# A change to a kernel

A Trainium2 kernel in raw Bass. Each change is traced through the code before it is run; then its result is given, and at the end why.

## The inputs

From the reference program:

~~~python
D_MODEL = 1024
BATCH = 1
SEQ = 256
DEPTH = 4
DEC_BATCH = 8
DEC_SEQ = 16
PAST_LEN = 128
CHUNK = 64
N_META = 16
N_MIXERS = 3
N_A = (DEPTH + N_MIXERS - 1) // N_MIXERS
N_B = (DEPTH + N_MIXERS - 2) // N_MIXERS
N_C = DEPTH // N_MIXERS
N_HEADS = 16
N_KV_HEADS = 4
HEAD_DIM = D_MODEL // N_HEADS
GROUP = N_HEADS // N_KV_HEADS
IDX_HEADS = 8
IDX_DIM = 64
TOP_K_MAX = 256
Q_BLOCK = 128
NEG_INF = -1e30
N_BUCKETS = 32
MAX_DISTANCE = 128
D_RNN = D_MODEL
LRU_BLOCKS = 4
LRU_BLOCK = D_RNN // LRU_BLOCKS
CONV_B = 4
LRU_C = 8.0
CONV_C = 3
D_FF = -(-8 * D_MODEL // (3 * 256)) * 256
RMS_EPS = 1e-6
kernel_name = "hybrid_dsa_rglru_shortconv_stream_step"
~~~

The reference program's inputs, by name, type and shape:

~~~text
x_prompt: float32 [1, 256, 1024]
x_sample: float32 [8, 16, 1024]
cache_k: float32 [2, 8, 128, 4, 64]
cache_v: float32 [2, 8, 128, 4, 64]
cache_kidx: float32 [2, 8, 128, 64]
state_h: float32 [1, 8, 1024]
state_conv_b: float32 [1, 8, 3, 1024]
state_conv_c: float32 [1, 8, 2, 1024]
meta_tokens: float32 [16, 1024]
rel_bias: float32 [32, 16]
norm_mix: float32 [4, 1024]
norm_ffn: float32 [4, 1024]
norm_final: float32 [1024]
a_wq: float32 [2, 1024, 1024]
a_wk: float32 [2, 1024, 256]
a_wv: float32 [2, 1024, 256]
a_wo: float32 [2, 1024, 1024]
a_wiq: float32 [2, 1024, 512]
a_wik: float32 [2, 1024, 64]
a_wiw: float32 [2, 1024, 8]
b_wy: float32 [1, 1024, 1024]
b_by: float32 [1, 1024]
b_wx: float32 [1, 1024, 1024]
b_bx: float32 [1, 1024]
b_conv_w: float32 [1, 4, 1024]
b_conv_b: float32 [1, 1024]
b_wr: float32 [1, 4, 256, 256]
b_br: float32 [1, 1024]
b_wi: float32 [1, 4, 256, 256]
b_bi: float32 [1, 1024]
b_lam: float32 [1, 1024]
b_wo: float32 [1, 1024, 1024]
b_bo: float32 [1, 1024]
c_win: float32 [1, 1024, 3072]
c_conv_w: float32 [1, 3, 1024]
c_wo: float32 [1, 1024, 1024]
f_wg: float32 [4, 1024, 2816]
f_wu: float32 [4, 1024, 2816]
f_wd: float32 [4, 2816, 1024]
~~~

## The kernel

This version passes the check below. Parts that the changes do not touch are left out, as marked.

~~~python
from contextlib import ExitStack
import numpy as np
import concourse.bass as bass
from concourse import mybir
F32 = mybir.dt.float32
F32R = mybir.dt.float32r
BF16 = mybir.dt.bfloat16
ALU = mybir.AluOpType
ACT = mybir.ActivationFunctionType
D = 1024
CH = D // 128
META, SEQ = 16, 256
NP_TOK = META + SEQ
NB, NQ, PAST = 8, 16, 128
# ... lines 15 to 33 left out
RING = 4
# ... lines 35 to 44 left out
def rec_unit(kind, m):
    k = REC.index((kind, m))
    return k, sum(1 for kd, _ in REC[:k] if kd != "g")
# ... lines 48 to 54 left out
def bucket_runs():
    ends = BUCKET_FROM[1:] + [REL + 1]
    runs = []
    for b, (lo, hi) in enumerate(zip(BUCKET_FROM, ends)):
# ... lines 59 to 68 left out
def core_groups(a):
    groups = []
    for gp in range(2):
        for t, r0 in ((0, 0), (0, 2), (1, 0), (1, 2)) if gp == 0 else ((0, 0), (1, 0), (0, 2), (1, 2)):
            groups.append([("prompt", gp, (t, gi, r)) for r in (r0, r0 + 1) for gi in range(2)])
        for half in range(2):
            groups.append([("sample", gp, 4 * half + b) for b in range(4)])
        if a == 0:
            groups.append([("meta", gp, 0)])
    return groups
GROUPS = [core_groups(a) for a in range(2)]
ITEMS = [[it for g in GROUPS[a] for it in g] for a in range(2)]
N_IT = [len(i) for i in ITEMS]
IB = [0, N_IT[0]]
GROUP_OF = [[g for g, its in enumerate(GROUPS[a]) for _ in its] for a in range(2)]
LAST = [[max(n for n, h in enumerate(GROUP_OF[a]) if h == g) for g in range(len(GROUPS[a]))] for a in range(2)]
GB = [0, len(GROUPS[0])]
PROMPT = [[n for n, it in enumerate(ITEMS[a]) if it[0] == "prompt"] for a in range(2)]
PB = [0, len(PROMPT[0])]
def buffer_of(a, g):
    return (g - len(GROUPS[a]) // 2 * GROUPS[a][g][0][1]) % 2
def turn_uses(a):
    at, k = [], 0
    for its in GROUPS[a]:
        kind, _, what = its[0]
        for s in range(len(its)):
            if kind == "meta" or (kind == "prompt" and what[0]):
# ... lines 96 to 103 left out
def slot_of(a, n):
    g = GROUP_OF[a][n]
    return n - (LAST[a][g] - len(GROUPS[a][g]) + 1)
def fours(a, g):
    return sum(len(its) == 4 for its in GROUPS[a][:g])
def fourth(a, k):
    return [g for g, its in enumerate(GROUPS[a]) if len(its) == 4][k]
FB = [0, fours(0, len(GROUPS[0]))]
SLOT_COL = (0, 256, 128, 384)
def samples(a, g):
    return sum(its[0][0] == 'sample' for its in GROUPS[a][:g])
SB = [0, samples(0, len(GROUPS[0]))]
def out_groups(a):
    og, k = [], 0
    for gp in range(2):
        for its in GROUPS[a]:
# ... lines 120 to 122 left out
            if kind == "prompt":
# ... lines 124 to 131 left out
LAG_NORM, LAG_TURN, LAG_COPY, LAG_PV, LAG_HI, LAG_LO = 1, 3, 4, 5, 6, 7
WO_TAIL = 9
Q_LATE = 8
def dense_steps(a):
    half = N_IT[a] // 2
    steps = [[] for _ in range(N_IT[a] + LAG_PV + 1)]
    for b in range(32):
        steps[b * (half + Q_LATE) // 32].append((b // 8, b % 8))
    first, last = half + Q_LATE, N_IT[a] + LAG_PV - 1
    for b in range(32):
        n = first + b * (last - first + 1) // (32 - WO_TAIL) if b < 32 - WO_TAIL else last + 1
        steps[n].append((4 + b // 8, b % 8))
    return steps
DENSE = [dense_steps(a) for a in range(2)]
OPENING = (11, 18, 20, 22)
def step_of(a, k, b):
    return next(n for n, blocks in enumerate(DENSE[a]) if (k, b) in blocks)
def program(nc, w_all, x_t, params, consts, rel_t, st_b, st_h, st_c, ck_t, cki_t, cv,
            y_t, k_t, v_t, ki_t, h_o, cb_o, cc_o):
    ctx = ExitStack()
    with ctx:
        cursor = [nc.sbuf_base if not callable(nc.sbuf_base) else nc.sbuf_base()]
        cursor[0] = (cursor[0] + 63) // 64 * 64
        def at(name, shape, dt, offset):
            return nc.alloc_sbuf_tensor_at(name, shape, dt, offset=offset)
# ... lines 157 to 171 left out
        def sem(name):
            return ctx.enter_context(nc.semaphore(name))
# ... lines 174 to 180 left out
        w_hi, w_lo = sb("w_hi", [128, RING, 1024], F32R), sb("w_lo", [128, RING, 1024], F32R)
# ... lines 182 to 214 left out
        R = Region(rh, hbytes)
# ... lines 216 to 226 left out
        few_t = at("few_t", [128, 512], F32, R.at + 4096)
        assert R.at + 6144 <= R.end
        ki_s = R.sb("ki_s", [128, NB, KEYS_S])
        R = Region(rb, buf_bytes)
# ... lines 231 to 234 left out
        NR = 4
# ... lines 236 to 244 left out
        R = Region(rtemp, 4 * T * 4)
        NL = 5
# ... lines 247 to 252 left out
        R = Region(rh, hbytes)
# ... lines 254 to 262 left out
        R = Region(rh, hbytes)
# ... lines 264 to 268 left out
        bank = [ctx.enter_context(nc.psum_tensor(f"bank{n}", [128, 512], F32)) for n in range(8)]
# ... lines 270 to 282 left out
        silu_ready = sem("silu_ready")
        hid_ready = sem("hid_ready")
        hid_hi = sem("hid_hi")
        in_x = [sem(f"in_x{n}") for n in range(CH // 2)]
        in_par, in_small, in_rel, in_cache = sem("in_par"), sem("in_small"), sem("in_rel"), sem("in_cache")
        in_bias = sem("in_bias")
        zeroed, ZEROED = sem("zeroed"), 6 + NL
        scores_copied = sem("scores_copied")
        half_done = sem("half_done")
        first_done = sem("first_done")
        set_up = sem("set_up")
        consts_made = sem("consts_made")
        pool_set = sem("pool_set")
        rel_out = sem("rel_out")
        step = sem("step")
        y_out = sem("y_out")
        out_sem = sem("out_sem")
        aux_done = sem("aux_done")
        aux_ready = sem("aux_ready")
        sc_done = sem("sc_done")
        relu_done = sem("relu_done")
        summed = sem("summed")
        wsum_done = sem("wsum_done")
        masks = sem("masks")
        vt_done, vt_ready = sem("vt_done"), sem("vt_ready")
        lg_done, lg_ready = sem("lg_done"), sem("lg_ready")
        ex_done, pn_ready, biased_ready = sem("ex_done"), sem("pn_ready"), sem("biased_ready")
        tr_done = sem("tr_done")
        pt_copied = sem("pt_copied")
        pv_done = sem("pv_done")
        first_hi, first_lo, in_second = sem("first_hi"), sem("first_lo"), sem("in_second")
        few_ready, v_spread, rinv_ready = sem("few_ready"), sem("v_spread"), sem("rinv_ready")
        few_spread, v_meta_ready = sem("few_spread"), sem("v_meta_ready")
        o_hi, o_ready = sem("o_hi"), sem("o_ready")
        conv_ready, conv_hi = sem("conv_ready"), sem("conv_hi")
        gelu_ready, xb_ready = sem("gelu_ready"), sem("xb_ready")
        rows_set, tap_ready = sem("rows_set"), sem("tap_ready")
        xc_fed = sem("xc_fed")
        gate_out = sem("gate_out")
        th_ready, decays = sem("th_ready"), sem("decays")
        q_ready, sqrt_ready = sem("q_ready"), sem("sqrt_ready")
        h0_ready, xs_ready = sem("h0_ready"), sem("xs_ready")
        tail, yh_ready, hy_hi = sem("tail"), sem("yh_ready"), sem("hy_hi")
        hist = sem("hist")
        gated = sem("gated")
        gained = sem("gained")
        sq_in, part_sq = sem("sq_in"), sem("part_sq")
        last_sq, front_sq, front_x, diag_ready = sem("last_sq"), sem("front_sq"), sem("front_x"), sem("diag_ready")
        rows_twice, row_copied, y_pool = sem("rows_twice"), sem("row_copied"), sem("y_pool")
        rows_out = sem("rows_out")
        y_ready = sem("y_ready")
        def width(item):
            kind, _, what = item
            return (KEYS_A, KEYS_B)[what[0]] if kind == "prompt" else KEYS_S if kind == "sample" else META
        def turned(item):
            kind, _, what = item
            if kind == "prompt":
                return [META, META + 128] if what[0] else [META]
            return [0]
        def dense_bank(a, k):
            return bank[(TILE0[LAYER_OF_A[a]] + 13 + k % 2) % 4]
        def logit_bank(a, n):
            return bank[(TILE0[LAYER_OF_A[a]] + 15 + n % 2) % 4]
        def few_upto(a, n):
            return 4 * FB[a] + sum(ITEMS[a][i][0] != "meta" for i in range(n + 1))
        def few_turned(a, g):
            kind, gp, what = GROUPS[a][g][0]
            t = pt[gp][buffer_of(a, g)]
            return t[:, 2, 384:512] if kind == "prompt" and what[0] else t[:, 1, 128:256]
        def uses_upto(a, g):
            return UB[a] + USE[a][LAST[a][g]][0] + 1
# ... lines 354 to 378 left out
        def out_views(a, g, dst):
            kind, gp, what = GROUPS[a][g][0]
            ps = bank[6 + OUT[a][g][0] % 2]
            rows = [slice(0, 64), slice(64, 128)]
            h = slice(4 * gp, 4 * gp + 4)
            if kind == "prompt":
                c = META + 128 * what[0]
                return [(ps[:, 0:512].rearrange("p (r q) -> p r q", r=4), dst[:, h, c:c + 128])]
            if kind == "sample":
                c = S0 + NQ * what
                return [(ps[rows[gi], :].rearrange("p (b1 b2 g r q) -> p g r b2 b1 q", b1=2, b2=2, g=2, r=4)[:, gi, :, b2],
                         dst[rows[gi], h, c:c + 64].rearrange("p r (b2 b1 q) -> p r b2 b1 q", b2=2, b1=2)[:, :, b2])
                        for gi in range(2) for b2 in range(2)]
            return [(ps[rows[gi], 64 * gi:64 * gi + 64].rearrange("p (r q) -> p r q", r=4), dst[rows[gi], h, 0:META])
                    for gi in range(2)]
        def backwards(v):
            n = v.shape[-1]
            return bass.AP(v.tensor, offset=v.offset + n - 1, ap=[list(v.ap[0]), [-1, n]])
        block = ctx.enter_context(nc.Block())
        @block.sync
        def _(sp):
            def load(i, u, k):
# ... lines 401 to 403 left out
                src = w_all[u] if i is None else w_all[bass.ds(i * k + u, 1)].rearrange("o p n -> (o p) n")
                sp.dma_start(raw[:, s, :], src).then_inc(raw_in[s], 16)
# ... lines 406 to 412 left out
            for dst, src in ((cst, consts), (stb, st_b), (sth, st_h), (stc, st_c)):
                sp.dma_start(dst[:], src).then_inc(in_small, 16)
# ... lines 415 to 422 left out
            def load_halves(w):
                for n in range(8):
# ... lines 425 to 427 left out
                    src = w_all[m:m + 2, :, c:c + 512].rearrange("o p n -> p o n")
                    sp.dma_start(raw[:, u % RING, :].rearrange("p (o n) -> p o n", o=2), src).then_inc(raw_in[u % RING], 16)
# ... lines 430 to 440 left out
        def _(pool):
            pool.memset(ones[:], 1.0).then_inc(pool_set, 1)
            pool.memset(eps_c[:], EPS).then_inc(pool_set, 1)
            def zeros_of_scores():
                for v in (w_blk, kiz, qi_blk):
                    pool.memset(v[:], 0.0).then_inc(zeroed, 1)
            def zeros_of_core():
                for v in (kz[:], q_blk[:]):
                    pool.memset(v, 0.0).then_inc(zeroed, 1)
            def load_core(a):
                pool.dma_start(bias_p[:], bass.AP(scratch.tensor, offset=RELW - 1 - (REL - META - 128) - (NP_TOK - 1),
                                                  ap=[[1, 128], [RELW, HEADS], [1, NP_TOK]])).then_inc(in_bias, 16)
                for pr in range(2):
                    pool.dma_start(bias_s[:, pr, :], bass.AP(scratch.tensor, offset=8 * pr * RELW + RELW - 1 - (REL - PAST) - (KEYS_S - 1),
                                   ap=[[RELW, 8], [1, NQ], [1, KEYS_S]])).then_inc(in_bias, 16)
                    pool.dma_start(bias_m[:, pr, :], bass.AP(scratch.tensor, offset=8 * pr * RELW + RELW - 1 - REL - (META - 1),
# ... lines 457 to 474 left out
            def histories(rows, first, step_, width, n):
                v = rows[:, :, first - width:first]
                return bass.AP(v.tensor, offset=v.offset, ap=[list(v.ap[0]), list(v.ap[1]), [step_, n], [1, width]])
            def rows_of_core(a):
                pool.wait_ge(in_bias, 96 * (a + 1))
                pool.wait_ge(vt_done, a + 1)
                pool.memset(few_t[:], 0.0).then_inc(zeroed, 1)
                def biased(j):
                    _, gp, (t, gi, r) = ITEMS[a][PROMPT[a][j]]
                    keys = width(ITEMS[a][PROMPT[a][j]])
# ... lines 485 to 489 left out
                def few_keys(n):
                    kind, gp, _ = ITEMS[a][n]
                    if kind == "meta":
                        return
                    f, s = fours(a, GROUP_OF[a][n]), slot_of(a, n)
                    if f >= 2:
                        pool.wait_ge(tr_done, UB[a] + USE[a][LAST[a][fourth(a, f - 2)]][0] + 1)
                    pool.wait_ge(rinv_ready, IB[a] + n + 1)
                    c = 0 if kind == "prompt" else PAST
# ... lines 499 to 559 left out
            for v in lg:
                pool.memset(v[:], 0.0).then_inc(zeroed, 1)
            for l in range(DEPTH):
                if l in LAYER_OF_A:
                    a = LAYER_OF_A.index(l)
                    if a:
# ... lines 566 to 570 left out
                        for v in lg:
                            pool.memset(v[:], 0.0).then_inc(zeroed, 1)
# ... lines 573 to 575 left out
                    for gi in range(2):
                        rows = slice(64 * gi, 64 * gi + 64)
                        pool.dma_start(k_t[a][rows, :, 0:NP_TOK], kz[rows, gi, :, :]).then_inc(out_sem, 16)
# ... lines 579 to 601 left out
        def _(pe):
            def unit(i, u, k, blocks, rhs, c0, ps, first, last, fed_from=None, cols=128, done=True, half=None, after=None):
# ... lines 604 to 610 left out
                for n, (b, kc) in enumerate(blocks):
# ... lines 612 to 615 left out
                    wh, wl = (w[:, s, b * 128:b * 128 + cols] for w in (w_hi, w_lo))
# ... lines 617 to 621 left out
                    elif half is not None and n == len(blocks) - 1:
# ... lines 623 to 658 left out
            def attention(l, a):
# ... lines 660 to 678 left out
                for n, c in enumerate((META, META + 128, S0)):
# ... lines 680 to 691 left out
                def score(k):
# ... lines 693 to 699 left out
                    elif k < 12:
# ... lines 701 to 703 left out
                    elif k % 2 == 0 and k < 28:
# ... lines 705 to 710 left out
                    elif k == 29:
# ... lines 712 to 719 left out
                def values_by_token():
# ... lines 721 to 723 left out
                    for n in range(5):
                        for ch in range(2):
                            col = 256 * (n % 2) + 128 * ch
                            if n < 2:
                                src = v_f[:, ch, META + 128 * n:META + 128 * n + 128]
                            else:
                                src = v_p[:, ch, 4 * (n - 2):4 * (n - 2) + 4, :].rearrange("p b k -> p (b k)")
                            mm = pe.transpose(bank[5 + n // 2][:, col:col + 128], src, ident)
# ... lines 732 to 740 left out
                def dense(k, b):
# ... lines 742 to 755 left out
                    wh, wl = (w[:, u % RING, 128 * b:128 * b + 128] for w in (w_hi, w_lo))
# ... lines 757 to 761 left out
                    elif k >= 4 and b == 3:
                        mm.then_inc(half_done, 1)
                def logits(n):
                    kind, gp, what = ITEMS[a][n]
                    keys = width(ITEMS[a][n])
# ... lines 767 to 771 left out
                    if kind == "prompt":
# ... lines 773 to 775 left out
                    elif kind == "sample":
# ... lines 777 to 785 left out
                def turn(n):
                    k, h, ends = USE[a][n]
                    g, s = GROUP_OF[a][n], slot_of(a, n)
                    if h == 0:
                        if k >= 2:
                            pe.wait_ge(pt_copied, UB[a] + k - 1)
# ... lines 792 to 796 left out
                    for i, c in enumerate(turned(ITEMS[a][n])):
# ... lines 798 to 800 left out
                        pe.wait_ge(few_ready, 4 * FB[a] + 4 * f + 4)
                        mm = pe.transpose(ps[:, 256:384], few[f % 2][:], ident)
                    if ends:
                        mm.then_inc(tr_done, 1)
                def values(g):
                    kind, gp, what = GROUPS[a][g][0]
                    p = pt[gp][buffer_of(a, g)]
                    og, ends = OUT[a][g]
                    pe.wait_ge(pt_copied, uses_upto(a, g))
                    if og >= 2:
                        pe.wait_ge(o_ready, OB[a] + og - 1)
                    ps = bank[6 + og % 2]
                    if kind == "prompt":
                        col = 128 * what[2]
                        for i in range(2 if what[0] else 1):
                            for gi in range(2):
                                v = 64 * (2 * gp + gi)
                                pe.matmul(ps[64 * gi:64 * gi + 64, col:col + 256], v_tok[:, i, v:v + 64],
                                          p[:, i, 256 * gi:256 * gi + 256], start=(i == 0), stop=False)
                        pe.wait_ge(v_meta_ready, a + 1)
                        for s in range(4):
                            gi, c = s % 2, col + 128 * (s // 2)
                            v = 64 * (2 * gp + gi)
                            mm = pe.matmul(ps[64 * gi:64 * gi + 64, c:c + 128], v_meta[:, s, v:v + 64], few_turned(a, g),
                                           start=False, stop=(s >= 2))
                    elif kind == "sample":
                        pe.wait_ge(in_bias, 96 * (a + 1))
                        for n, (_, _, b) in enumerate(GROUPS[a][g]):
                            for gi in range(2):
                                rows, v = slice(64 * gi, 64 * gi + 64), 64 * (2 * gp + gi)
                                cols = slice(SLOT_COL[n] + 64 * gi, SLOT_COL[n] + 64 * gi + 64)
                                pe.matmul(ps[rows, cols], v_c[:, b, v:v + 64], p[:, 0, cols], start=(n == 0), stop=False)
                        pe.wait_ge(few_spread, SB[a] + samples(a, g) + 1)
                        for gi in range(2):
                            rows, v = slice(64 * gi, 64 * gi + 64), 64 * (2 * gp + gi)
                            half = lambda t: t.rearrange("p (s g c) -> p g s c", s=4, g=2)[:, gi]
                            mm = pe.matmul(half(ps[rows, :]), v_tok[:, 2 + what // 4, v:v + 64], half(few_t[:]), start=False, stop=True)
                    else:
                        mm = pe.matmul(ps[:, 0:128], v_meta[0:META, 0, 128 * gp:128 * gp + 128], p[0:META, 0, 0:128],
                                       start=True, stop=True)
                    mm.then_inc(pv_done, 1)
                for n in range(N_IT[a] + LAG_PV + 1):
                    if n < N_IT[a]:
                        logits(n)
                    for k, b in DENSE[a][n]:
                        dense(k, b)
                    if 0 <= n - LAG_TURN < N_IT[a]:
                        turn(n - LAG_TURN)
                    for g, e in enumerate(LAST[a]):
                        if e + LAG_PV == n:
                            values(g)
                pe.wait_ge(o_ready, OB[a] + N_OUT[a])
                pe.wait_ge(lg_ready, IB[a] + N_IT[a])
                for m in range(8):
                    j, u = 25 + m, u0 + 21 + m // 2
                    pe.wait_ge(evacuated, t0 + (j - 1 if m < 2 else j - 3))
                    unit(None, u, 0, [(4 * (m % 2) + b, 4 + b) for b in range(4)], (b_hi, b_lo), c0, bank[(t0 + j) % 4],
                         True, True, done=(m % 2 == 1), half=(first_done if m % 2 == 0 else None))
            def recurrent(l):
                u0, t0, f = UNIT0[l], TILE0[l], FED[l]
                for k, (kind, m) in enumerate(REC):
                    if kind == "g":
                        pe.wait_ge(xc_fed, 2 * m + 2)
                        if not m:
                            pe.wait_ge(rstd_ready, 2 * l + 1)
# ... lines 866 to 886 left out
                u0, t0, f = UNIT0[l], TILE0[l], FED[l]
                project(l, u0, t0, 6, (a_hi, a_lo), 0, f["in"], 2 * l)
                project(l, u0 + 24, t0 + 24, 2, (b_hi, b_lo), 0, f["v"])
            pe.wait_ge(pool_set, 1)
            for _ in range(WARM_UP):
                pe.matmul(bank[7][:, 0:128], ones[:], ones[:], start=True, stop=True)
            attention(0, 0)
            ffn(0)
            recurrent(1)
            ffn(1)
            conv(2)
            ffn(2)
            attention(3, 1)
            ffn(3)
            tile_of = lambda v, c: v[:, META + 128 * c:META + 128 * c + 128]
            pe.wait_ge(acc_ready, acc_count(8, CH - 1))
            for c in range(3):
                pe.matmul(bank[4][:, 8 * c:8 * c + 8], tile_of(sqsum, c), ones[:, 0:8], start=(c == 0), stop=False)
            for _ in range(TAIL_BUSY):
                pe.matmul(bank[7][:, 0:128], ones[:], ones[:], start=True, stop=True)
            pe.wait_ge(front_sq, 1)
            for c in range(2):
                pe.matmul(bank[4][:, 8 * c:8 * c + 8], tile_of(gate_s, c), ones[:, 0:8], start=False, stop=False)
            pe.wait_ge(last_sq, 1)
            pe.matmul(bank[4][:, 16:24], tile_of(gate_s, 2), ones[:, 0:8], start=False, stop=True).then_inc(ss_done, 1)
            for _ in range(TAIL_BUSY):
                pe.matmul(bank[7][:, 0:128], ones[:], ones[:], start=True, stop=True)
            for c in range(3):
                pe.wait_ge(diag_ready, c + 1)
# ... lines 916 to 926 stand in the diff
            act.dma_start(x[:, 1, :], x_t[:, 1, :]).then_inc(in_second, 16)
            act.dma_start(x[:, 4:6, :], x_t[:, 4:6, :]).then_inc(in_x[2], 16)
            def split(i, k, u):
                if i is None and u >= NU:
                    return
                s = u % RING
                if u >= RING:
                    act.wait_ge(unit_used, aff(i, k, u - RING + 1))
                act.wait_ge(raw_in[s], aff(i, 4 * k, 16 * (u // RING + 1)))
                nc.scalar.activation(w_hi[:, s, :], raw[:, s, :], ACT.Copy).then_inc(hi_ready, 1)
            def normed(n, m, tile, dst, g):
                if tile is not None:
                    act.wait_ge(evacuated, tile + 1)
                nc.scalar.activation(dst[:, m, :], x[:, m, :], ACT.Copy, scale=par[:, g, m:m + 1]).then_inc(xhi, 1)
            tables = [-1]
            def table(func):
                tables[0] += 1
                nc.scalar.activation(warm[:, tables[0]:tables[0] + 1], ones[:, 0:1], func)
            def rms(n):
                if n == 0:
                    act.wait_ge(pool_set, 2)
                act.wait_ge(ss_done, n + 1)
                nc.scalar.activation(std[:], bank[4][:, 0:T], ACT.Sqrt, bias=eps_c[:], scale=1.0 / D).then_inc(std_ready, 1)
            def residual(l, u_end, tile, dst, g):
                table(ACT.Sqrt)
                for m in range(CH):
                    for u in range(u_end[m][0], u_end[m][1]):
                        split(None, 0, u + AHEAD)
                    if dst is not None:
                        normed(None, m, tile + m, dst, g)
                    elif g == P_NFIN:
# ... lines 958 to 961 left out
                        nc.scalar.activation(yg[:, m, :], x[:, m, :], ACT.Copy, scale=par[:, g, m:m + 1]).then_inc(gained, 1)
# ... lines 963 to 970 left out
            def ffn(l):
# ... lines 972 to 975 left out
                with act.Fori(0, FCH // 2) as i:
                    for j in range(2):
# ... lines 978 to 982 left out
                        dst = h_hi[:, bass.ds(i * 2 + j, 1), c0:T].rearrange("p o t -> p (o t)")
                        nc.scalar.activation(dst, hid_s[:, c0:T], ACT.Copy).then_inc(hid_hi, 1)
# ... lines 985 to 987 left out
            def attention(l, a):
# ... lines 989 to 993 left out
                def relu(r):
                    act.wait_ge(sc_done, 20 * a + r + 1)
                    src = bank[6 + r % 2]
# ... lines 997 to 1005 left out
                        keys = KEYS_S
                        dst = relu_s[r - 12][:]
                    nc.scalar.activation(dst, src[:, 0:keys], ACT.Relu).then_inc(relu_done, 1)
                for j, (lo, hi) in zip((5, 6, 7, 8), ((0, 8), (8, 14), (14, 18), (18, 20))):
                    split(None, 0, u0 + j + AHEAD)
                    for r in range(lo, hi):
                        relu(r)
                for j in (9, 10, 11, 12):
                    split(None, 0, u0 + j + AHEAD)
                    if j == 10 and a == 0:
                        act.wait_ge(set_up, 1)
                        nc.scalar.activation(small[:, 2, :], small[:, 1, :], ACT.Exp, scale=-1.0).then_inc(set_up, 1)
                def exp(n):
                    keys = width(ITEMS[a][n])
                    act.wait_ge(lg_ready, IB[a] + n + 1)
                    b8 = n % 8
                    nc.scalar.activation(lg[n % NL][:, 0:keys], lg[n % NL][:, 0:keys], ACT.Exp, bias=nmx[:, b8:b8 + 1],
                                         scale=-1.0, accum_out=esum[:, b8:b8 + 1]).then_inc(ex_done, 1)
                def copies(n):
                    k = USE[a][n][0]
                    kind, gp, what = ITEMS[a][n]
                    g, s = GROUP_OF[a][n], slot_of(a, n)
                    p, ps = pt[gp][buffer_of(a, g)], bank[4 + k % 2]
                    act.wait_ge(tr_done, UB[a] + k + 1)
                    if g >= 2:
                        act.wait_ge(pv_done, GB[a] + g - 1)
                    if gp and buffer_of(a, g):
                        act.wait_ge(unit_used, u0 + 17)
                    tiles = 3 if s == 3 else 2
# ... lines 1035 to 1043 stand in the diff
                    act.wait_ge(vt_ready, a + 1)
                    for s in range(4):
                        ins = nc.scalar.activation(v_meta[:, s, :], bank[6][:, 0:256], ACT.Copy,
                                                   scale=cst[:, C_BSEL + 2 * s:C_BSEL + 2 * s + 1])
                    ins.then_inc(v_meta_ready, 1)
                def high(g):
                    act.wait_ge(pv_done, GB[a] + g + 1)
                    if g < 2:
                        act.wait_ge(out_sem, 16 * OUTS[l])
                    for src, dst in out_views(a, g, b_hi):
                        ins = nc.scalar.activation(dst, src, ACT.Copy)
                    ins.then_inc(o_hi, 1)
                start = [step_of(a, k, 0) for k in range(8)]
                for n in range(N_IT[a] + LAG_HI):
                    if 0 <= n - LAG_COPY < N_IT[a] and USE[a][n - LAG_COPY][2]:
                        copies(n - LAG_COPY)
                    for g, e in enumerate(LAST[a]):
                        if e + LAG_HI == n and OUT[a][g][1]:
                            high(g)
                    if n < N_IT[a]:
                        exp(n)
                    if n == 2:
                        values_of_meta()
                    for k in range(8):
                        if start[k] == n:
                            split(None, 0, u0 + 13 + k + AHEAD)
                residual_pairs(u0 + 21, t0 + 25, a_hi, P_NFFN + l)
            def recurrent(l):
                u0, t0 = UNIT0[l], TILE0[l]
# ... lines 1073 to 1080 left out
                def high(m):
                    act.wait_ge(conv_ready, m + 1)
                    nc.scalar.activation(b_hi[:, m, :], xc[:, m, :], ACT.Copy).then_inc(conv_hi, 1)
                def gate(w):
                    act.wait_ge(unit_used, u0 + rec_unit("g", w)[0] + 1)
                    for half in range(2):
                        m = 2 * w + half
                        for g, dst in enumerate((a_r, ti)):
# ... lines 1089 to 1104 left out
                def merged_high(m):
                    act.wait_ge(yh_ready, m + 1)
                    nc.scalar.activation(b_hi[:, m, :], y_b[:, m, :], ACT.Copy).then_inc(hy_hi, 1)
# ... lines 1108 to 1124 left out
            def conv(l):
                u0, t0 = UNIT0[l], TILE0[l]
                rms(2 * l)
                for m in range(CH):
# ... lines 1129 to 1131 left out
                    nc.scalar.activation(b_hi[:, m, :], hid_s[:], ACT.Copy).then_inc(conv_hi, 1)
# ... lines 1133 to 1139 left out
            nc.scalar.activation(w_hi[:, 0, 0:512], raw[:, 0, 0:512], ACT.Copy).then_inc(first_hi, 1)
            act.wait_ge(in_second, 16)
            normed(None, 1, None, a_hi, P_NMIX)
            nc.scalar.activation(w_hi[:, 0, 512:1024], raw[:, 0, 512:1024], ACT.Copy).then_inc(hi_ready, 1)
# ... lines 1144 to 1162 left out
            nc.scalar.activation(silu_s[:, 0:T - META], bank[6][:, 0:T - META], ACT.Copy).then_inc(row_copied, 1)
# ... lines 1164 to 1169 left out
        def _(dve):
            steps = [0]
            def chain(ins):
                steps[0] += 1
                ins.then_inc(step, 1)
                dve.wait_ge(step, steps[0])
            def split(i, k, u):
# ... lines 1177 to 1180 left out
                nc.vector.tensor_tensor(w_lo[:, s, :], raw[:, s, :], w_hi[:, s, :].bitcast(F32), ALU.subtract).then_inc(lo_ready, 1)
# ... lines 1182 to 1191 left out
            def scaled(dst, ps, c0=0, rows=128, src=None):
                src = ps[0:rows, 0:T - c0] if src is None else src
                return nc.vector.tensor_tensor(dst, src, rstd[0:rows, c0:T], ALU.mult)
# ... lines 1195 to 1225 left out
            def ffn(l):
                u0, t0, c0 = UNIT0[l] + MIX[l], TILE0[l] + MIXT[l], C0[l]
                rms(2 * l + 1)
                with dve.Fori(0, FCH // 2) as i:
                    for j in range(2):
# ... lines 1231 to 1241 left out
                        m = bass.ds(i * 2 + j, 1)
# ... lines 1243 to 1247 left out
            def attention(l, a):
                u0, t0 = UNIT0[l], TILE0[l]
                c0 = C0[l]
                rows = [slice(0, 64), slice(64, 128)]
# ... lines 1252 to 1260 left out
                scaled(kiw[0:72, :], ps, rows=72).then_inc(evacuated, 1)
                def indexer_q(j):
                    ps = tile(1 + j)
                    if j == 0:
                        dve.wait_ge(zeroed, ZEROED * a + 3)
                    nc.vector.tensor_tensor(qi_t[:, j, :], ps[:, 0:SEQ], rstd[:, META:S0], ALU.mult)
                    for par_, p in enumerate(rows):
                        c = 64 * par_ + NQ * j
                        ins = nc.vector.tensor_tensor(qi_blk[p, :, c:c + NQ], streams(ps[p, SEQ:T - META]), streams(rstd[p, S0:T]), ALU.mult)
                    ins.then_inc(evacuated, 1)
# ... lines 1271 to 1273 left out
                for par_, p in enumerate(rows):
                    ins = nc.vector.tensor_copy(kiz[p, par_, :], kiw[0:64, 0:NP_TOK])
                ins.then_inc(aux_ready, 1)
                for par_ in range(2):
                    ins = nc.vector.tensor_tensor(
# ... lines 1279 to 1281 left out
                ins.then_inc(aux_ready, 1)
                nc.vector.tensor_copy(ki_s[0:64, :, PAST:KEYS_S], streams(kiw[0:64, S0:T]))
                nc.vector.tensor_copy(ki_s[64:128, :, PAST:KEYS_S], streams(kiw[0:64, S0:T])).then_inc(step, 1)
                steps[0] += 1
# ... lines 1286 to 1290 left out
                for odd in range(2):
                    ins = nc.vector.tensor_tensor(
# ... lines 1293 to 1295 left out
                ins.then_inc(aux_ready, 1)
# ... lines 1297 to 1299 left out
                def sums(r):
# ... lines 1301 to 1305 left out
                    for n, h in enumerate(heads):
                        src = relu_p[s % NR][:, keys * n:keys * n + keys]
                        if h == 0:
                            ins = nc.vector.tensor_scalar(w, src, w_tok[:, t, 0:1], None, ALU.mult)
                        else:
                            ins = nc.vector.scalar_tensor_tensor(out=w, in0=src, scalar=w_tok[:, t, h:h + 1], in1=w,
                                                                 op0=ALU.mult, op1=ALU.add)
                        if n < len(heads) - 1:
                            chain(ins)
                    ins.then_inc(summed, 1)
# ... lines 1316 to 1322 left out
                def mask_made(t):
                    nc.vector.tensor_scalar(mask[t][:], work[t][:], TAKEN, MASKED, ALU.not_equal, ALU.mult).then_inc(masks, 1)
                def keys_out(k):
                    ps = done(5 + k)
                    if k == 0:
                        dve.wait_ge(zeroed, ZEROED * a + 4)
                    if k < 2:
                        for gi, p in enumerate(rows):
                            nc.vector.tensor_tensor(kz[p, gi, k, :], ps[p, 0:S0], rstd[p, 0:S0], ALU.mult)
                        nc.vector.tensor_tensor(k_s[:, :, k, PAST:KEYS_S], streams(ps[:, S0:T]), streams(rstd[:, S0:T]),
                                                ALU.mult).then_inc(evacuated, 1)
                    else:
                        scaled(v_f[:, k - 2, :], ps).then_inc(evacuated, 1)
                def queries(dst, src, r):
                    return nc.vector.scalar_tensor_tensor(out=dst, in0=src, scalar=HD ** -0.5, in1=r, op0=ALU.mult, op1=ALU.mult)
                def queries_out(m, ps):
                    if m == 0:
                        dve.wait_ge(zeroed, ZEROED * a + 5)
                    gp, r = m // 4, m % 4
                    queries(q_t[:, m, :], ps[:, META - c0:S0 - c0], rstd[:, META:S0])
                    for gi, p in enumerate(rows):
                        c = 64 * gi + NQ * r
                        if not c0:
                            queries(q_blk[p, gp, NB, c:c + NQ], ps[p, 0:META], rstd[p, 0:META])
                        ins = queries(q_blk[p, gp, 0:NB, c:c + NQ], streams(ps[p, S0 - c0:T - c0]), streams(rstd[p, S0:T]))
                    ins.then_inc(evacuated, 1)
                def values_out():
                    dve.wait_ge(vt_done, a + 1)
# ... lines 1351 to 1366 stand in the diff
                    nc.vector.tensor_copy(v_p[:, :, 0:4, 0:META], v_f[:, :, 0:META].rearrange("p c (o q) -> p c o q", o=1)
                                          .to_broadcast([128, 2, 4, META])).then_inc(v_spread, 1)
                split(None, 0, u0 + 5 + AHEAD)
                for r in range(8):
                    sums(r)
                if a == 0:
                    constants()
                admitted(0)
                keys_out(0)
                split(None, 0, u0 + 6 + AHEAD)
                for r in range(8, 12):
                    sums(r)
                admitted(1)
                for _ in range(2):
                    take(0)
                keys_out(1)
                split(None, 0, u0 + 7 + AHEAD)
                for _ in range(4):
                    take(0)
                keys_out(2)
                split(None, 0, u0 + 8 + AHEAD)
                for _ in range(2):
                    take(0)
                mask_made(0)
                keys_out(3)
                spread()
                split(None, 0, u0 + 9 + AHEAD)
                for _ in range(3):
# ... lines 1395 to 1397 left out
                for _ in range(2):
# ... lines 1399 to 1406 left out
                for _ in range(2):
# ... lines 1408 to 1411 left out
                dve.wait_ge(zeroed, ZEROED * a + 5 + NL)
                def reduced(n):
                    kind, gp, what = ITEMS[a][n]
                    keys = width(ITEMS[a][n])
# ... lines 1416 to 1419 left out
                    if kind == "prompt":
# ... lines 1421 to 1423 left out
                        bias = bm[j % 3][:, 0:keys]
                    elif kind == "sample":
                        bias = backwards(bias_s[:, gp, :])
                    else:
                        bias = backwards(bias_m[:, gp, :])
                    nc.vector.tensor_tensor_reduce(lg[n % NL][:, 0:keys], logit_bank(a, n)[:, 0:keys], bias, -1.0, 3.0e38,
                                                   ALU.add, ALU.min, nmx[:, n % 8:n % 8 + 1]).then_inc(lg_ready, 1)
                def normalise(n):
                    kind, gp, what = ITEMS[a][n]
                    dve.wait_ge(ex_done, IB[a] + n + 1)
                    b8 = n % 8
                    nc.vector.reciprocal(rinv[:, b8:b8 + 1], esum[:, b8:b8 + 1]).then_inc(rinv_ready, 1)
                    dve.wait_ge(rinv_ready, IB[a] + n + 1)
                    row = lg[n % NL][:, META:width(ITEMS[a][n])] if kind == "prompt" else lg[n % NL][:, 0:PAST]
                    nc.vector.tensor_scalar(row, row, rinv[:, b8:b8 + 1], None, ALU.mult).then_inc(pn_ready, 1)
                def low(g):
                    dve.wait_ge(o_hi, OB[a] + OUT[a][g][0] + 1)
                    for (src, dst), (_, hi) in zip(out_views(a, g, b_lo), out_views(a, g, b_hi)):
                        ins = nc.vector.tensor_tensor(dst, src, hi.bitcast(F32), ALU.subtract)
                    ins.then_inc(o_ready, 1)
                def half_out(m):
                    if m % 2:
                        dve.wait_ge(unit_used, u0 + 17 + m // 2 + 1)
                    else:
                        dve.wait_ge(half_done, 4 * a + m // 2 + 1)
                    xm = x[:, m, c0:T]
                    nc.vector.tensor_tensor(xm, dense_bank(a, 4 + m)[:, 0:T - c0], xm, ALU.add).then_inc(evacuated, 1)
                start = [step_of(a, k, 0) for k in range(8)]
                ends = [step_of(a, k, 7) for k in range(4)] + [step_of(a, 4 + m // 2, 4 * (m % 2) + 3) for m in range(8)]
# ... lines 1453 to 1461 stand in the diff
                        low(len(LAST[a]) - 1)
                    for k in range(12):
                        if ends[k] + 1 == n:
                            if k < 4:
                                dve.wait_ge(unit_used, u0 + 13 + k + 1)
                                queries_out(4 + k, dense_bank(a, k))
                            else:
                                half_out(k - 4)
                    for g, e in enumerate(LAST[a]):
                        if e + LAG_LO == n < N_IT[a] + LAG_LO - 1 and OUT[a][g][1]:
                            low(g)
                    if n in OPENING:
                        split(None, 0, u0 + 12 + OPENING.index(n) + AHEAD)
                    for k in range(len(OPENING) - 1, 8):
                        if start[k] + 1 == n:
                            split(None, 0, u0 + 13 + k + AHEAD)
                    if n == 2:
                        take(1)
                    if n == 3:
                        mask_made(1)
                    if n in (4, 6, 8, 10, 12):
                        take(2)
                    if n == 13:
                        mask_made(2)
                dve.wait_ge(evacuated, t0 + 25)
                residual_pairs(u0 + 21, lambda m: bank[(t0 + 25 + m) % 4], c0, FIRST0[l], P_NFFN + l)
            def recurrent(l):
                u0, t0 = UNIT0[l], TILE0[l]
                rows = lambda v: v.rearrange("p (b w) -> p b w", b=NB)
                def copy_out(k, kind, m):
# ... lines 1492 to 1497 left out
                    else:
                        nc.vector.tensor_tensor(xe[:, m, 3:XC_P], ps[:, 0:S0], rstd[:, 0:S0], ALU.mult)
                        nc.vector.tensor_tensor(rows(xe[:, m, XC_P:XCW])[:, :, 3:XC_S], rows(ps[:, S0:T]), rows(rstd[:, S0:T]),
                                                ALU.mult).then_inc(evacuated, 1)
                def taps(m):
# ... lines 1503 to 1511 left out
                    nc.vector.scalar_tensor_tensor(out=rows(xc[:, m, S0:T]), in0=rows(xe[:, m, XC_P:XCW])[:, :, 3:XC_S], scalar=cw(3),
                                                   in1=rows(cv[:, XC_P:XCW])[:, :, 0:NQ], op0=ALU.mult, op1=ALU.add).then_inc(conv_ready, 1)
# ... lines 1514 to 1518 left out
                def recur(m0):
                    pair = (m0, m0 + 1)
                    first = lambda m: rows(xc[:, m, S0:T])[:, :, 0]
# ... lines 1522 to 1525 left out
                    for n, m in enumerate(pair):
# ... lines 1527 to 1529 left out
                    for n, m in enumerate(pair):
# ... lines 1531 to 1557 left out
            def conv(l):
# ... lines 1559 to 1561 left out
                rows = lambda v: v.rearrange("p (b w) -> p b w", b=NB)
                for m in range(CH):
                    nc.vector.tensor_copy(rows(ce[:, m, CC_P:CCW])[:, :, 0:2], stc[:, m, :, :])
                for m in range(CH):
# ... lines 1566 to 1573 left out
                    nc.vector.tensor_tensor(rows(ce[:, m, CC_P:CCW])[:, :, 2:CC_S], rows(gate_s[:, S0:T]), rows(up_s[:, S0:T]),
# ... lines 1575 to 1583 left out
                    chain(nc.vector.scalar_tensor_tensor(out=rows(cc2[:, S0:T]), in0=rows(ce[:, m, CC_P:CCW])[:, :, 2:CC_S], scalar=cw(2),
                                                         in1=rows(cc1[:, CC_P:CCW])[:, :, 0:NQ], op0=ALU.mult, op1=ALU.add))
# ... lines 1586 to 1593 left out
            def constants():
# ... lines 1595 to 1602 left out
                nc.vector.tensor_copy(
                    sel_b[:].rearrange("p b (r q) -> p b r q", r=8),
                    bass.AP(cst[:].tensor, offset=cst[:, C_ID:C_ID + 128].offset,
                            ap=[list(cst[:].ap[0]), [NQ, NB], [0, 8], [1, NQ]])).then_inc(consts_made, 1)
# ... lines 1607 to 1627 left out
            nc.vector.tensor_tensor(w_lo[:, 0, 0:512], raw[:, 0, 0:512], w_hi[:, 0, 0:512].bitcast(F32), ALU.subtract).then_inc(first_lo, 1)
# ... lines 1629 to 1631 left out
            nc.vector.tensor_tensor(w_lo[:, 0, 512:1024], raw[:, 0, 512:1024], w_hi[:, 0, 512:1024].bitcast(F32),
# ... lines 1633 to 1640 left out
            for n, m in enumerate((0, 2, 4, 6)):
# ... lines 1642 to 1674 left out
def _units(a):
    units = []
    for l in range(DEPTH):
# ... lines 1678 to 1684 left out
        elif l % 3 == 1:
# ... lines 1686 to 1701 left out
def kernel(**inputs):
# ... lines 1703 to 1716 left out
    ins = {
# ... lines 1718 to 1729 left out
    ins = {k: np.ascontiguousarray(v) for k, v in ins.items()}
# ... lines 1731 to 1735 left out
    args = {k: nc.dram_tensor(f"in_{k}", v.shape, mybir.dt.from_np(v.dtype), kind="ExternalInput").ap() for k, v in ins.items()}
    args |= {k: nc.dram_tensor(f"out_{k}", s, F32, kind="ExternalOutput").ap() for k, s in outs.items()}
    program(nc, **args)
    got = run(nc, [{f"in_{k}": v for k, v in ins.items()}], core_ids=[0]).results[0]
# ... lines 1740 to 1746 left out
    p, s = slice(0, NP_TOK), slice(NP_TOK, T)
# ... lines 1748 to 1752 left out
~~~

## The check

Each version is built for the chip and then run in the instruction-level simulator with its race detector on. The run must end, and the outputs must be finite and agree with the reference within bounds. A version can fail by a data race, a semaphore race, a deadlock, NaN or inf, wrong values, a read of memory that it has not written, or a refusal by the build. The simulator fills memory that was never written with NaN and refuses most reads of bytes that still belong to an earlier tile.

## Change 1, to the kernel above

~~~diff
--- before.py
+++ after.py
@@ -916,11 +916,6 @@
                 mm = pe.matmul(bank[5][:, 128 * c:128 * c + 128], ones[:], up_s[:, 128 * c:128 * c + 128], start=True, stop=True)
             mm.then_inc(rows_out, 1)
             pe.matmul(bank[6][:, 0:T - META], ones[:], up_s[:, 0:T - META], start=True, stop=True).then_inc(rows_twice, 1)
-            over = lambda steps: bass.AP(w_lo[:].tensor, offset=w_lo[:].offset, ap=[list(w_lo[:].ap[0])] + steps)
-            for line, turns in ((4, 2), (4, 4), (4, 10), (4, 20), (4, 50), (8, 2), (8, 5), (8, 25), (16, 5)):
-                for _ in range(3):
-                    pe.matmul(bank[7][:, 0:400], w_hi[:, 0, 0:128], over([[line, turns], [line * turns, 400 // (line * turns)], [1, line]]),
-                              start=True, stop=True)
         @block.scalar
         def _(act):
             act.dma_start(x[:, 0, :], x_t[:, 0, :]).then_inc(in_x[0], 16)
@@ -1035,9 +1030,21 @@
                     src = ps[:, 0:128 * tiles].rearrange("p (i q) -> p i q", i=tiles)
                     if kind == "prompt" and what[0]:
                         nc.scalar.activation(p[:, 0:tiles, SLOT_COL[s]:SLOT_COL[s] + 128], src, ACT.Copy).then_inc(pt_copied, 1)
-                    elif kind != "meta":
+                    elif kind == "prompt":
                         halves = p[:, 0:2, :].rearrange("p i (c q) -> p (i c) q", q=256)
                         nc.scalar.activation(halves[:, 0:tiles, 128 * (s // 2):128 * (s // 2) + 128], src, ACT.Copy).then_inc(pt_copied, 1)
+                    elif kind == "sample":
+                        halves = p[:, 0, :].rearrange("p (c q) -> p c q", q=256)
+                        nc.scalar.activation(halves[:, :, 128 * (s // 2):128 * (s // 2) + 128], src[:, 0:2, :], ACT.Copy).then_inc(pt_copied, 1)
+                        if s == 3:
+                            if samples(a, g) == 0:
+                                act.wait_ge(zeroed, ZEROED * (a + 1))
+                            else:
+                                act.wait_ge(pv_done, GB[a] + max(h for h in range(g) if GROUPS[a][h][0][0] == "sample") + 1)
+                            for slot in range(4):
+                                rows = slice(32 * slot, 32 * slot + 32)
+                                ins = nc.scalar.activation(few_t[rows, SLOT_COL[slot]:SLOT_COL[slot] + 128], ps[rows, 256:384], ACT.Copy)
+                            ins.then_inc(few_spread, 1)
                     else:
                         nc.scalar.activation(p[0:META, 0, 0:128], ps[0:META, 0:128], ACT.Copy).then_inc(pt_copied, 1)
                 def values_of_meta():
@@ -1351,16 +1358,6 @@
                     nc.vector.tensor_copy(v_tok[:, 0:2, :].rearrange("p t c -> p (t c)"), bank[5][:])
                     nc.vector.tensor_copy(v_tok[:, 2, :], bank[6][:, 256:512])
                     nc.vector.tensor_copy(v_tok[:, 3, :], bank[7][:, 0:256]).then_inc(vt_ready, 1)
-                def few_out(g):
-                    dve.wait_ge(pt_copied, uses_upto(a, g))
-                    dve.wait_ge(zeroed, ZEROED * (a + 1))
-                    if samples(a, g):
-                        dve.wait_ge(pv_done, GB[a] + max(h for h in range(g) if GROUPS[a][h][0][0] == "sample") + 1)
-                    turned = few_turned(a, g)
-                    for s in range(4):
-                        rows = slice(32 * s, 32 * s + 32)
-                        ins = nc.vector.tensor_copy(few_t[rows, SLOT_COL[s]:SLOT_COL[s] + 128], turned[rows, :])
-                    ins.then_inc(few_spread, 1)
                 def spread():
                     dve.wait_ge(evacuated, t0 + 9)
                     nc.vector.tensor_copy(v_p[:, :, 4:12, 0:NQ], v_f[:, :, S0:T].rearrange("p c (b q) -> p c b q", b=NB)).then_inc(v_spread, 1)
@@ -1453,9 +1450,6 @@
                 for n in range(N_IT[a] + LAG_LO):
                     if n < N_IT[a]:
                         reduced(n)
-                    for g, e in enumerate(LAST[a]):
-                        if e + LAG_COPY == n and ITEMS[a][e][0] == "sample":
-                            few_out(g)
                     if 0 <= n - LAG_NORM < N_IT[a]:
                         normalise(n - LAG_NORM)
                     if n == N_IT[a] + LAG_LO - 1:
~~~

### Trace

1. The diff, in order.
 - PE tail: removes 27 warm-style matmuls that write bank 7 and read `w_hi`/`w_lo`. No wait or increment goes with them.
 - ACT `copies`: the prompt t=0 branch keeps its form. A new sample branch writes `p[:, 0, :]`. At s=3 it adds four copies of `ps[rows, 256:384]` into `few_t`, with waits on `zeroed` and `pv_done` and an increment of `few_spread`.
 - DVE: deletes `few_out` (waits on `pt_copied`, `zeroed`, `pv_done`; increment of `few_spread`).
 - DVE loop: deletes its call at LAG_COPY.

2. PE tail. The last remaining matmul carries `rows_twice`, and the removed ones carried no increment. Nothing printed reads bank 7 after them. Closed.

3. Shape of the sample copy. Previously `p[:, 0:2, :]` was seen as (i c) with q=256, and tiles 0 and 1 went to i=0, c=0 and c=1. The new view `p[:, 0, :]` as (c q) gives the same two places: columns 0:128 and 256:384 for s=1, and 128:256 and 384:512 for s=3. `src[:, 0:2, :]` matches as [128, 2, 128], also when tiles=3.

4. Values in `few_t`. The third tile previously went to `p[:, 1, 128:256]`, which is what `few_turned` returns for a sample. It came from `ps[:, 256:384]`. The new copies read that source directly, rows 32*slot, into the same `few_t` columns. `values` for samples reads `p[:, 0, cols]` and `few_t` only, so the absent `p[:, 1]` part is not read there. Values are the same.

5. Operand legality. ACT may read fp32 PSUM and write SBUF. Start partitions are 0, 32, 64 and 96, and input and output rows agree. Nothing for the build to refuse.

6. First writer and reuse of `few_t`. The Pool memset increments `zeroed`. For the first sample group ACT waits on `ZEROED * (a + 1)`. For later ones it waits on `pv_done` of the preceding sample group, which covers the matmul that read `few_t`. The zero blocks off the diagonal stay zero. Closed by these waits.

7. Can the new `pv_done` wait deadlock? For the second half, with last item e, ACT does `copies(e)` at step e+4. PE does `values` of the previous sample group at step (e-4)+5 = e+1. That needs the previous `few_spread`, issued by ACT at step e, and turns up to e-2. PE at step e+1 needs nothing from ACT at step e+4 or later. No cycle.

8. Count of `few_spread`: one increment per sample group, on the last of four ACT copies. PE waits for `SB[a] + samples(a, g) + 1`. Only ACT increments it now. The Trainium skill's PSUM page describes the ScalarE queue as strict FIFO, and the increment sits on the engine instruction itself. The count agrees.

9. Who protects the bank that the new copies read? The sample copy at s=3 is `...Copy).then_inc(pt_copied, 1)`, and the four reads of `ps[rows, 256:384]` come after it. `ps` is `bank[4 + k % 2]`. The PE guard is `if k >= 2: pe.wait_ge(pt_copied, UB[a] + k - 1)`. For use K+2 this asks for UB+K+1, which the first copy of use K already supplies. Question: does PE reach use K+2 without passing `few_spread` of that group?

10. Ordinary case: the first sample half of gp 0, last item e, use K for slots 2 and 3. The next group is the second half: items e+1 and e+2 are use K+1, and items e+3 and e+4 are use K+2. `turn(e+3)` is issued at PE step e+6. `values(g)` stands at step e+5 and waits on `few_spread`. PE has therefore waited for the four reads. This case closes.

11. Second half of gp 0 with a=0: `core_groups(0)` appends `[("meta", gp, 0)]` next. By `if kind == "meta" or (kind == "prompt" and what[0])`, meta is treated apart from the pairs. `copies` takes it as one item at `ps[0:META, 0:128]`. So e+1 is use K+1. The next group is gp 1, (0,0), t=0, so item e+2 is slot 0 of use K+2, with h=0. `turn(e+2)` is at PE step e+5. Inside a step the order is logits, dense, turn, then values. So `turn(e+2)` is issued before `values(g)` waits on `few_spread`. The rest of `turn_uses` is left out, but the printed branch and copy shapes give this numbering.

12. Does something else order them? `turn(e+2)` needs the normalised row e+2, so it needs `exp(e+2)`, which ACT does at step e+2, before `copies(e)` at step e+4. `logits(e+5)` shares a bank with e+3, whose release is DVE's `reduced(e+3)`. That is not behind ACT's step e+4 either. The earlier `values` at step e+1 precedes it. The `pt_copied` wait covers only the first activation. The dense feed waits are partly left out; the weight splits run units ahead and stand after `copies` only on some steps, so no printed line makes them cover this point.

13. What overlaps: PE transposes item e+2 into bank 4+K%2 while ACT may still read columns 256:384 of all four quadrants of that bank. The transpose of a slot 0 item likely lands below column 256, so the bytes may differ. The Trainium skill's PSUM page says a TensorE write and a ScalarE read in one bank and quadrant at once raise a collision even on disjoint columns, so protection must be by bank. The values may therefore survive while the access is still a conflict.

14. Same question elsewhere. With a=1 there is no meta; the next gp 1 group is t=0 and pairs up, so K+2 begins at e+3 and closes as in step 10. After the gp 1 second half with a=0, only meta follows. The exposed place is one point in the first attention layer.

15. Removed DVE waits. `few_out` waited on `pt_copied` and `zeroed`. The logit rows written later by `reduced` are guarded in lines left out. `low` waits on `o_hi`, which follows `pv_done`. No second fault is shown.

16. Weighing: values, counts and progress hold. The one open access is the ACT read of bank 4+K%2 after `pt_copied` has already released it, at the sample-to-meta-to-prompt boundary of layer 0. The forecast is an unordered PSUM bank access. The doubt is whether the bytes or the timing make it visible, and whether a left-out wait covers it.

Verdict before the run: it fails with a data race (chance of passing: 37 in 100).

### Result

The version failed with a data race.

~~~text
PsumBankConflict: PSUM bank conflict (core 0): PE WRITE(bank5) and the earlier Activation READ(bank5) both use PSUM bank 5, partitions 0-31, and nothing orders them: the earlier instruction is Activation instruction #121 and engine PE is only synchronized with Activation instructions through #120.
Prior Instruction I-7661 : ACT Activation wait:S[pv_done]>=5 out=[dt.float32@few_t_110_set:[[512, 32], [1, 128]]] in=[dt.float32@bank5_set+256:[[512, 32], [1, 128]], 0, 1, 0] func=ActivationFunctionType.Copy 
Current Instruction I-2162 :  PE Matmult wait:S[pn_ready]>=26 out=[dt.float32@bank5_set:[[512, 128], [1, 128]]] in=[dt.float32@cst_68_set:[[280, 128], [1, 128]], dt.float32@lg0_134_set+16:[[272, 128], [1, 128]]] start_tensor_calc=True stop_tensor_calc=True is_transpose=True tile_size=(128, 128) tile_position=(0, 0) 
~~~

## Trying a fix

Step 11 found it. PE's `pn_ready` 26 marks item 25, slot 0 of use K+2; Activation's `pv_done` 5 marks group 5's first `few_t` copy, #121, still reading bank 5. PE is ordered only through #120, the copy carrying `pt_copied`, so that increment must follow the four reads.

~~~diff
--- before.py
+++ after.py
@@ -1035,6 +1035,4 @@
                         nc.scalar.activation(halves[:, 0:tiles, 128 * (s // 2):128 * (s // 2) + 128], src, ACT.Copy).then_inc(pt_copied, 1)
                     elif kind == "sample":
-                        halves = p[:, 0, :].rearrange("p (c q) -> p c q", q=256)
-                        nc.scalar.activation(halves[:, :, 128 * (s // 2):128 * (s // 2) + 128], src[:, 0:2, :], ACT.Copy).then_inc(pt_copied, 1)
                         if s == 3:
                             if samples(a, g) == 0:
@@ -1046,4 +1044,6 @@
                                 ins = nc.scalar.activation(few_t[rows, SLOT_COL[slot]:SLOT_COL[slot] + 128], ps[rows, 256:384], ACT.Copy)
                             ins.then_inc(few_spread, 1)
+                        halves = p[:, 0, :].rearrange("p (c q) -> p c q", q=256)
+                        nc.scalar.activation(halves[:, :, 128 * (s // 2):128 * (s // 2) + 128], src[:, 0:2, :], ACT.Copy).then_inc(pt_copied, 1)
                     else:
                         nc.scalar.activation(p[0:META, 0, 0:128], ps[0:META, 0:128], ACT.Copy).then_inc(pt_copied, 1)
~~~

With the `few_t` copies first, the increment of `pt_copied` comes from the last Activation read of the bank, so the guard in `turn` covers all of them. Counts stay the same. The new risk is a cycle, because `pt_copied` now stands behind `pv_done` or `zeroed`; the preceding sample group's `values` needs only earlier work, so none appears. A second fault over ordering that `few_out` gave DVE remains possible in left-out lines, but looks unlikely. Chance of passing: 87 in 100.

The patched version passed the check.

The pass confirms that the reads and the release are now in order; the patched version was not run on a chip. The patch cures the fault and leaves the four direct PSUM copies in place. Moving the increment is one way to order them, not the only one: a wait of PE on `few_spread` before the write of use K+2 would also cover the reads, as the one in `values` does in step 10. It gives up the chance for the s=3 copy into `p` to run before the wait on `pv_done` or `zeroed`. The separate wait on `few_spread` in `values` is now covered by the wait on `pt_copied`. No other printed place needs mending.

## Why change 1 failed

The PSUM page of the Trainium skill gives the rule: two engines in one bank and quadrant at once collide even on disjoint columns, so PE's next write to the bank must be ordered after the last read, by the release or by another wait. Before the change `few_out` copied `few_t` from `p` in SBUF, so no PSUM read followed the release. A chip would raise an error, and the read could return wrong data, whenever the two accesses overlap in time (not run).

The trace in hindsight. Steps 9 and 11 decided it and hold. Step 11 rested on left-out lines of `turn_uses`, and step 12 on left-out waits; the message bears out the numbering and shows that no such wait covers the reads. It also settles step 13's "likely lands below column 256": the write covers columns 0 to 127 and the read starts at 256, so the conflict is over the bank. The patched version passed, so the check shows no second fault behind the first.

To carry over. When a change adds reads of a PSUM bank after the copy whose semaphore releases that bank, check every later writer, especially where a use that takes one item instead of two brings that writer ahead of another wait. Compare by bank and quadrant, since disjoint columns do not protect.
